# A change to a kernel

A Trainium2 kernel in raw Bass. Each change is traced through the code before it is run; then its result is given, and at the end why.

## The inputs

From the reference program:

~~~python
D_MODEL = 1024
BATCH = 1
SEQ = 1024
DEPTH = 1
D_ATT = D_MODEL // 2
D_SSM = D_MODEL - D_ATT
HEAD_DIM = 64
ATT_HEADS = D_ATT // HEAD_DIM
ATT_KV_HEADS = 2
GQA = ATT_HEADS // ATT_KV_HEADS
KV_DIM = ATT_KV_HEADS * HEAD_DIM
L_CMP = 32
CMP_STRIDE = 16
L_SLC = 64
TOP_N = 8
WIN = 256
QBLK = 128
FORCE_SCORE = 1.0e4
NEG_INF = -1.0e30
SSM_HEAD_DIM = 64
SSM_HEADS = D_SSM // SSM_HEAD_DIM
SSM_GROUPS = 2
HEADS_PER_GROUP = SSM_HEADS // SSM_GROUPS
D_STATE = 128
CONV_W = 4
SSD_CHUNK = 128
D_CONV = D_SSM + 2 * SSM_GROUPS * D_STATE
N_EGROUPS = 4
EXPERTS_PER_GROUP = 4
N_EXPERTS = N_EGROUPS * EXPERTS_PER_GROUP
TOP_K_INNER = 2
D_EXPERT = 256
SPLIT_SIZES = (D_ATT, KV_DIM, KV_DIM, KV_DIM, KV_DIM, KV_DIM, KV_DIM, ATT_HEADS * 3, D_SSM, D_CONV, SSM_HEADS)
D_IN = sum(SPLIT_SIZES)
EPS = 1e-6
kernel_name = "nsa_ssd_hymba_hiermoe_trunk"
~~~

The reference program's inputs, by name, type and shape:

~~~text
x: float32 [1, 1024, 1024]
attn_norm_w: float32 [1, 1024]
w_in: float32 [1, 1024, 2848]
q_norm_w: float32 [1, 64]
k_norm_w: float32 [1, 3, 64]
cmp_pe: float32 [1, 2, 32, 64]
cmp_w1: float32 [1, 2, 2048, 64]
cmp_w2: float32 [1, 2, 64, 64]
attn_out_norm_w: float32 [1, 512]
conv_w: float32 [1, 4, 1024]
conv_b: float32 [1, 1024]
dt_bias: float32 [1, 8]
A_log: float32 [1, 8]
D_skip: float32 [1, 8]
ssm_norm_w: float32 [1, 512]
w_out: float32 [1, 1024, 1024]
ffn_norm_w: float32 [1, 1024]
router_g_w: float32 [1, 1024, 4]
router_g_b: float32 [1, 4]
router_e_w: float32 [1, 1024, 16]
router_e_b: float32 [1, 16]
w_gate: float32 [1, 16, 1024, 256]
w_up: float32 [1, 16, 1024, 256]
w_down: float32 [1, 16, 256, 1024]
~~~

## The kernel

This version passes the check below. Parts that the changes do not touch are left out, as marked.

~~~python
from collections import namedtuple
from contextlib import ExitStack
import concourse.bass as bass
from concourse import mybir
F32 = mybir.dt.float32
BF16 = mybir.dt.bfloat16
I32 = mybir.dt.int32
ACT = mybir.ActivationFunctionType
ALU = mybir.AluOpType
AX = mybir.AxisListType
P = 128
D = 1024
S = 1024
NT = S // P
KD = D // P
HD = 64
NH = 8
NG = 2
GQ = NH // NG
BANK = 512
N_CMP = 63
N_BLK = 16
# ... lines 23 to 26 left out
D_CONV = 1024
N_STATE = 128
SH = 8
# ... lines 30 to 33 left out
N_EXP = 16
# ... lines 35 to 39 left out
NGATE = 24
# ... lines 41 to 44 left out
COL_Q = 0
COL_KV = 512
COL_GATE = COL_KV + 6 * 128
COL_Z = COL_GATE + NGATE
COL_X = COL_Z + D_SSM
COL_DT = COL_X + D_CONV
D_IN = COL_DT + SH
KVB = 256 + NGATE + SH
Z_HEAD = 4
def shape_constants():
# ... lines 55 to 60 left out
    def key_rows(pos, live):
        hot = (pos[None] // HD == np.arange(N_BLK)[:, None]).astype(np.float32)
        sel = hot * live
# ... lines 64 to 90 left out
    rows = np.stack([valid & ~forced, np.where(forced, 1.0e4, np.where(valid, 0.0, -1.0))]).astype(np.float32)
# ... lines 92 to 102 left out
class Names:
    def __init__(self, nc, stack):
        self.nc, self.stack = nc, stack
    def sb(self, name, shape, dt=F32):
        return self.stack.enter_context(self.nc.sbuf_tensor(name, shape, dt))
    def ps(self, name, shape, dt=F32):
        return self.stack.enter_context(self.nc.psum_tensor(name, shape, dt))
    def sem(self, name):
        return self.stack.enter_context(self.nc.semaphore(name))
class Order:
    def __init__(self, engine, sem):
        self.engine, self.sem, self.n = engine, sem, 0
    def mark(self, ins):
        self.n += 1
        ins.then_inc(self.sem, 1)
    def wait(self):
        self.engine.wait_ge(self.sem, self.n)
    def done(self, ins):
        self.mark(ins)
        self.wait()
def build(nc, A, C, out, last="merge"):
# ... lines 124 to 126 left out
        M = {}
# ... lines 128 to 135 left out
    M["ident"] = sb("ident", [P, P])
# ... lines 137 to 141 left out
    M["qkT"] = sb("qkT", [HD, 4])
# ... lines 143 to 146 left out
    M["gate_dt"] = sb("gate_dt", [P, NT, 32])
    M["big_u"] = sb("big_u", [P, KD * S])
    M["big_w"] = sb("big_w", [P, 2 * KD * BANK])
    ring = sb("ring_gate_up", [P, 3 * 4096 + NT * (S + 3)])
# ... lines 151 to 163 left out
    M["misc"] = sb("misc", [P, 3 * 1024])
    M["ones"] = sb("ones", [P, P])[:, :]
    M["ffn_rows"] = sb("ffn_rows", [P, D])[:, :]
    M["ps"] = N.ps("ps", [P, 8, BANK])
# ... lines 168 to 199 left out
        M[name] = view if dt == F32 else view.bitcast(dt)
# ... lines 201 to 227 left out
def transpose_queries(nc, M, u, half):
    c, g = u // NG, u % NG
    dst = M["Q"][0:HD, u % 4, :].rearrange("p (h q) -> p h q", h=GQ)
    src = M["qn"][:, c, g * GQ * HD:(g + 1) * GQ * HD].rearrange("p (h d) -> p h d", h=GQ)
    for i in (2 * half, 2 * half + 1):
        for j in range(HD // 32):
            last = nc.vector.transpose(dst[j * 32:(j + 1) * 32, :, i * 32:(i + 1) * 32],
                                       src[i * 32:(i + 1) * 32, :, j * 32:(j + 1) * 32])
    return last
def project(nc, N, M, A, C, out):
    sem = N.sem
# ... lines 239 to 250 stand in the diff
    ss_q, rs_q = small[:, 16:80], small[:, 80:144]
    ss_k, rs_k = small[:, 144:176], small[:, 176:208]
# ... lines 253 to 259 stand in the diff
    t_full = sem("transposes_full")
    t_free = sem("transposes_evacuated")
    m_full = sem("product_full")
    q_ready = sem("q_normed")
    m_free_act = sem("product_copied")
    vec_full, vec_done = sem("vectors_transposed"), sem("vectors_copied")
    sq_ready, ss_ready, rs_ready = sem("squares_ready"), sem("square_sums_ready"), sem("rstd_ready")
    kn_ready = sem("k_normed")
    conv_in, conv_out, conv_silu = sem("conv_in_ready"), sem("conv_sum_ready"), sem("conv_silu_done")
    ord_act, ord_dve, ord_pool = sem("scalar_order1"), sem("vector_order1"), sem("pool_order1")
    pads = sem("pads_set")
# ... lines 271 to 274 left out
    kvcT = M["kvcT"]
    cols_of = lambda v: slice(v * HD, (v + 1) * HD)
    hid = M["hid"][:, 0:NG * 64].rearrange("p (g n) -> p g n", g=NG)
    w2 = M["cmp_w2"][:, 0:HD]
    k_nat = M["sel_tmp"][0:N_CMP, 0:P].rearrange("p (g d) -> p g d", g=NG)
# ... lines 280 to 297 stand in the diff
        lo, hi = x_weights(p)
# ... lines 299 to 313 stand in the diff
            def load_x(c):
# ... lines 315 to 334 stand in the diff
                    sp.dma_start(v, w_in[:, 4 * i:4 * i + 4, col:col + 2 * P]).then_inc(s_wx[p], 16)
            load_x(0)
            sp.dma_start(ident[:, :], C["ident"]).then_inc(s_const, 16)
# ... lines 338 to 341 left out
            sp.dma_start(r[48:52, :], A["attn_out_norm_w"].rearrange("a (m p) -> (a m) p", p=P)).then_inc(s_rows, 16)
            sp.dma_start(r[52:56, :], A["ssm_norm_w"].rearrange("a (m p) -> (a m) p", p=P)).then_inc(s_rows, 16)
# ... lines 344 to 374 stand in the diff
            vc = M["v_cmp"].rearrange("p (g n) -> p g n", g=NG)
# ... lines 376 to 380 left out
            sp.dma_start(M["before"], C["before"].partition_broadcast(P)).then_inc(s_small, 16)
            sp.wait_ge(q_zeroed, 1)
            for u in range(4):
                sp.dma_start(M["Q"][ROW_SLOPE:ROW_SLOPE + 1, u, :],
                             C["slope_row"][:, (u % NG) * BANK:(u % NG + 1) * BANK]).then_inc(s_slopes, 16)
# ... lines 386 to 391 left out
        def _(pe):
            state = {"t": 0, "m": 0}
            def t_bank(n_ops):
                t = state["t"]
                if t >= 4:
                    pe.wait_ge(t_free, t - 3)
                state["t"] += 1
# ... lines 399 to 408 stand in the diff
                pe.wait_ge(xn_ready, c + 1)
                for j in range(2):
                    b = t_bank(4)
                    for i in range(4):
# ... lines 413 to 444 stand in the diff
                    pe.wait_ge(x_added, 3 * p)
                elif n in (2, 4, 5):
                    pe.wait_ge(x_copied, 4 * p + {2: 1, 4: 2, 5: 3}[n])
                elif n == 3:
# ... lines 449 to 458 stand in the diff
                last.then_inc(x_full, 1)
            pe.wait_ge(s_const, 16)
            pe.wait_ge(s_rows, 8 * 16)
            nc.tensor.transpose(ps[:, 4, 0:64], M["vec_rows"][:, :], ident[0:64, 0:64])
# ... lines 463 to 505 stand in the diff
                    pe.wait_ge(s_cmp, 48)
                    pe.wait_ge(c_read, 1)
                    for l in range(16):
                        for v in range(2):
                            nc.tensor.matmul(ps[cols_of(v), 1, 0:NG * N_CMP].rearrange("e (g n) -> e g n", g=NG),
                                             M["cmp_w1"][:, v, l, :],
                                             kvcT[:, 2 * v:2 * v + 2, 2 * l:2 * l + CSTR * (N_CMP - 1) + 1:CSTR],
# ... lines 513 to 532 left out
        def _(act):
            o = Order(act, ord_act)
            nc.scalar.preload_act_table_set("natural_log_exp_and_others")
            def rstd(ss, rs, n):
                o.done(nc.scalar.activation(rs, ss, ACT.Ln, scale=1.0 / n, bias=M["eps"][:, 0:1]))
                return nc.scalar.activation(rs, rs, ACT.Exp, scale=-0.5)
            def x_stats(c):
# ... lines 540 to 564 stand in the diff
            x_stats(1)
# ... lines 566 to 598 stand in the diff
                    act.wait_ge(c_read, 2)
                    nc.scalar.activation(hid[:, :, 0:N_CMP], ps[:, 1, 0:NG * N_CMP].rearrange("e (g n) -> e g n", g=NG),
                                         ACT.Silu, bias=M["pe_bias"][:, 0:1]).then_inc(c_hid, 1)
                if c == 2:
                    nc.scalar.preload_act_table_set("natural_log_exp_and_others")
                    act.wait_ge(c_read, 3)
                    nc.scalar.activation(k_sq, ps[0:N_CMP, 0, 0:P], ACT.Square).then_inc(c_sq, 1)
# ... lines 606 to 608 left out
        @block.gpsimd
# ... lines 610 to 627 stand in the diff
                nc.gpsimd.tensor_tensor(s2, s1, a11, sub).then_inc(x_sums, 1)
                nc.gpsimd.tensor_tensor(s3, a11, a21, sub).then_inc(x_sums, 1)
# ... lines 630 to 649 stand in the diff
        def _(dve):
            o = Order(dve, ord_dve)
            V_ATT, V_CONVW, V_CONVB = M["V_ATT"], M["V_CONVW"], M["V_CONVB"]
            state = {"t": 0}
# ... lines 654 to 660 stand in the diff
                dve.wait_ge(t_full, state["t"])
                return (state["t"] - 1) % 4
            def evacuate_u(c):
                for j in range(2):
                    b = next_t()
                    nc.vector.tensor_tensor(uT[:, 4 * j:4 * j + 4, c * P:(c + 1) * P],
# ... lines 667 to 681 stand in the diff
            o.done(nc.vector.tensor_scalar(qkT[:, 0:1], qkT[:, 0:1], HD ** -0.5, None, ALU.mult))
            nc.vector.tensor_scalar(qkT[:, 1:4], qkT[:, 1:4], qkT[:, 0:1], None, ALU.mult).then_inc(vec_done, 1)
            dve.wait_ge(vec_done, 1)
            normalise_x(0)
            for c in range(NT):
# ... lines 687 to 736 stand in the diff
                if m >= 2:
# ... lines 738 to 740 left out
                o.done(nc.vector.tensor_scalar(a, conv[:, m, 3:3 + S], w(3), vecT[:, V_CONVB + m:V_CONVB + m + 1],
# ... lines 742 to 744 left out
                nc.vector.scalar_tensor_tensor(a, conv[:, m, 0:S], w(0), a, ALU.mult, ALU.add).then_inc(conv_out, 1)
# ... lines 746 to 763 left out
            nc.vector.tensor_reduce(ss_c, k_sq.rearrange("p (g d) -> p g d", g=NG), AX.X, ALU.add).then_inc(c_ss, 1)
# ... lines 765 to 773 left out
CMP, WIN, SEL = range(3)
# ... lines 775 to 788 left out
def attend(nc, N, M, A, C, out, next_tensor, next_vector):
    sem = N.sem
    ps, ident, identb, Q, qn = M["ps"], M["ident"], M["identb"], M["Q"], M["qn"]
# ... lines 792 to 797 left out
    uT = M["big_u"][:, :].rearrange("p (k t) -> p k t", k=KD)
    w_z = M["big_w"][:, KD * BANK:].rearrange("p (k n) -> p k n", k=KD)
# ... lines 800 to 810 left out
    before = M["before"].rearrange("p (j i) -> p j i", j=N_BLK)
# ... lines 812 to 867 left out
    piece_at, done = {}, 0
# ... lines 869 to 885 left out
    def tensor(pe):
# ... lines 887 to 891 left out
        def scores(j):
# ... lines 893 to 904 left out
            for i, h in enumerate(heads):
# ... lines 906 to 913 left out
                for part in range(0, len(blocks), 4):
                    inner = blocks[part:part + 4]
                    bank = 2 * (j % 2) + (i if len(heads) > 1 else part // 4)
# ... lines 917 to 921 left out
                    far = br == WIN and inner[0] == c - 2
# ... lines 923 to 931 left out
        def transposes(j):
            pe.wait_ge(exp_done, j + 1)
            at = 0
            for k, blocks in enumerate(banks_of(j)):
                bank = transpose_bank(weights_use[banks_before[j] + k])
# ... lines 937 to 985 left out
    def scalar(act):
# ... lines 987 to 1010 left out
        def copy_weights(j):
            if j >= 2:
                act.wait_ge(pv_done, j - 1)
            for k, blocks in enumerate(banks_of(j)):
                act.wait_ge(wT_full, banks_before[j] + k + 1)
                n, w, use = blocks[0][3], len(blocks) * P, banks_before[j] + k
                nc.scalar.activation(weightsT(j)[0:n, k * BANK:k * BANK + w], ps[0:n, 4 + weights_use[use] % 2, 0:w],
                                     ACT.Copy).then_inc(wT_done[k], 1)
# ... lines 1019 to 1130 left out
                    o.done(nc.vector.tensor_tensor(part(0), M["gate_dt"][:, :, NGATE:],
                                                   head_rows[:, 0, :].unsqueeze(1).broadcast_to([P, NT, SH]), ALU.add))
# ... lines 1133 to 1153 left out
    sem = N.sem
    ps, ident, identb, conv, z, tri = M["ps"], M["ident"], M["identb"], M["conv"], M["z"], M["tri"]
# ... lines 1156 to 1165 left out
    junk = M["misc"][:, 2048:2048 + 256]
# ... lines 1167 to 1199 left out
        tok = slice(3 + c * P, 3 + (c + 1) * P)
# ... lines 1201 to 1307 left out
        rows = M["head_rows"]
# ... lines 1309 to 1374 left out
    sem = N.sem
    ps = M["ps"]
# ... lines 1377 to 1385 left out
    ring_gu, ring_d = M["ring_gu"], M["ring_d"]
# ... lines 1387 to 1396 left out
    ident = M["ident"]
# ... lines 1398 to 1403 left out
        last = engine.value_load(M["last_slot"], min_val=PAIRS // P, max_val=SLOTS - 1)
# ... lines 1405 to 1410 left out
        s_w = M["s_expert"]
# ... lines 1412 to 1593 left out
    sem = N.sem
    ps, ident = M["ps"], M["ident"]
# ... lines 1596 to 1614 left out
    before = before_.rearrange("p (j i) -> p j i", j=N_BLK)
# ... lines 1616 to 1633 left out
    (B11, B12), (B21, B22) = M["w_quarter"]
    T1, T2, T4 = M["w_sum"]
    T3 = B12
    PAIRS_T, N_PROD = NT // 2, 7
# ... lines 1638 to 1642 left out
        _, a12, a21, _ = quarters(p)
        rows = [o_att[:, 2 * p + i, :].rearrange("p (k t) -> p k t", k=4) for i in range(2)]
# ... lines 1645 to 1661 left out
    junk, ffn_rows = M["misc"][:, 2048:2048 + D], M["ffn_rows"]
# ... lines 1663 to 1668 left out
    o_full, h_added, rs_ready, hn_ready = sem("out_products"), sem("h_additions"), sem("h_rstd_ready"), sem("hn_ready")
# ... lines 1670 to 1677 left out
    w_in, w_full = sem("weight_operands"), sem("weight_table_full")
# ... lines 1679 to 1766 left out
            def product(p, n, k0=0, k1=4):
                a, b, c = sum_banks(p)
                a11, a12, _, a22 = quarters(p)
                s1, s2, s3, s4 = cat_sums(p)
                bank, left, right, starts = [(a, a11, B11, True), (b, a12, B21, True), (a, s2, T2, False), (c, s1, T1, True),
                                             (a, s3, T3, False), (c, s4, B22, False), (a, a22, T4, False)][n]
                if k0 == 0:
                    read = [None, 6, 1, 7, 3, 4, 5][n]
                    if p == 1 and n in (0, 1, 3):
                        pe.wait_ge(h_added, (3, 2, None, 4)[n])
                    elif n in (1, 3):
                        pe.wait_ge(h_added, so_far(p - 1) + read)
                    elif n >= 2:
                        pe.wait_ge(h_added, so_far(p) + read)
                    if n >= 2:
                        pe.wait_ge(summed, 4 * (p - 1) + [2, 1, 3, 4, 1][n - 2])
                        if p == 1:
                            pe.wait_ge(M["w_out_sums"], [2, 1, 3, 1, 4][n - 2])
                for k in range(k0, k1):
                    last = nc.tensor.matmul(ps[:, bank, :], left[:, k, :], right[:, k, :], start=(k == 0 and starts),
                                            stop=(k == 3), skip_group_check=True)
                if k1 == 4:
                    last.then_inc(o_full, 1)
# ... lines 1790 to 2228 left out
~~~

## The check

Each version is built for the chip and then run in the instruction-level simulator with its race detector on. The run must end, and the outputs must be finite and agree with the reference within bounds. A version can fail by a data race, a semaphore race, a deadlock, NaN or inf, wrong values, a read of memory that it has not written, or a refusal by the build. The simulator fills memory that was never written with NaN and refuses most reads of bytes that still belong to an earlier tile.

## Change 1, to the kernel above

~~~diff
--- before.py
+++ after.py
@@ -239,12 +239,12 @@
     x_in = M["misc"][:, 0:2048].rearrange("p (b n) -> p b n", b=2)
     xn1 = M["misc"][:, 2048:3072]
     uT = M["big_u"][:, :].rearrange("p (k t) -> p k t", k=KD)
-    wbuf = M["big_w"][:, :].rearrange("p (b k n) -> p b k n", b=2, k=KD)
     conv, z, qn = M["conv"], M["z"], M["qn"]
-    square = conv[:, 6, 3:3 + BANK]
-    junk = conv[:, 7, 3:3 + D]
+    z_rows = z[:, :, :].rearrange("p c n -> p (c n)")
     kc_nat = M["o_att"]
-    ks_nat = conv[:, 5, 3:3 + 256]
+    junk = z_rows[:, 0:D]
+    square = [z_rows[:, D:D + BANK], xn1[:, 0:BANK]]
+    ks_nat = [z_rows[:, 1536:1792], xn1[:, 512:768]]
     acc = M["misc"][:, 0:2048].rearrange("p (b n) -> p b n", b=2)
     small = M["small"]
     ss_x, rs_x = small[:, 0:8], small[:, 8:16]
@@ -253,7 +253,7 @@
     ps, ident, vecT, qkT = M["ps"], M["ident"], M["vecT"], M["qkT"]
     s_const, s_rows = sem("const_loaded"), sem("rows_loaded")
     s_x = [sem("x_loaded0"), sem("x_loaded1")]
-    s_w = [sem("w_loaded0"), sem("w_loaded1")]
+    s_wb, s_wq, s_wa, s_wz = sem("w_window_loaded"), sem("w_q_loaded"), sem("w_keys_loaded"), sem("w_z_loaded")
     s_krows = sem("key_rows_loaded")
     x_stat = sem("x_rstd_ready")
     xn_ready = sem("xn_ready")
@@ -280,18 +280,35 @@
     k_sq = M["sel_tmp"][0:N_CMP, P:2 * P]
     ss_c, rs_c = small[0:N_CMP, 208:210], small[0:N_CMP, 210:212]
     w_in = A["w_in"][0].rearrange("(k p) n -> p k n", p=P)
-    Q_, KVA, KVB, Z_ = range(4)
-    T_X, T_KV = 2 * NT, 2 * NT
-    N_PAIR, N_PROD = KD // 2, 7
-    w_of_pair = [[conv[:, 2 + i, 3:3 + D] for i in range(2)]] + \
+    turns = [("x", 0), ("x", 0)]
+    for c in range(NT):
+        turns += ([("x", c + 1)] * 2 if c + 1 < NT else []) + ([("window", c - 1)] if c else [])
+    turns += [("window", NT - 1)]
+    key_tiles = [c for p in range(NT // 2) for c in (p + NT // 2, p)]
+    for c in key_tiles:
+        turns += [("cmp", c), ("sel", c)]
+    def turn(kind, c):
+        return max(i + 1 for i, t in enumerate(turns) if t == (kind, c))
+    LAST_X, LAST_TURN = turn("x", NT - 1), len(turns)
+    N_TOK, N_PROD = NT // 2, 7
+    N_PAIR = N_TOK + KD // 2
+    conv_rows = M["ring_gu"][:, 3 * 4096:]
+    w_window = M["big_w"][:, KD * BANK:KD * BANK + KD * 288].rearrange("p (k n) -> p k n", k=KD)
+    w_q = M["big_w"][:, 0:KD * BANK].rearrange("p (k n) -> p k n", k=KD)
+    w_key = conv_rows[:, 0:KD * BANK].rearrange("p (k n) -> p k n", k=KD)
+    w_z = M["big_w"][:, KD * BANK:].rearrange("p (k n) -> p k n", k=KD)
+    w_of_pair = [[conv[:, 4 + i, 3:3 + D] for i in range(2)]] + \
         [[M["big_w"][:, (2 * b + i) * D:(2 * b + i + 1) * D] for i in range(2)] for b in (0, 1, 0)]
     x_weights = lambda p: [v.rearrange("p (k n) -> p k n", k=4) for v in w_of_pair[p]]
     u_half = [[uT[:, 4 * i:4 * i + 4, j * BANK:(j + 1) * BANK] for j in range(2)] for i in range(2)]
     (B11, B12), (B21, B22) = u_half
     halves = lambda v: [v[:, i * 2048:(i + 1) * 2048].rearrange("p (k n) -> p k n", k=4) for i in range(2)]
     T1, T2 = halves(M["big_w"][:, KD * BANK:])
-    T3, T4 = halves(z[:, :, :].rearrange("p c n -> p (c n)"))
-    sums_even = xn1
+    T4, T3 = halves(z_rows)
+    quarter = lambda v: v.rearrange("p (k n) -> p k n", k=4)
+    Q1, Q2, Q3 = quarter(conv_rows[:, 4108:6156]), quarter(conv_rows[:, 6162:8210]), w_key[:, 0:4, :]
+    Q4 = quarter(M["misc"][:, 0:2048])
+    sums_even = {0: conv[:, 6, 3:3 + D], 2: xn1}
     sums_odd = M["o_att"][:, :, :].rearrange("p c n -> p (c n)")[:, 3064:3064 + D]
     x_banks = lambda p: [(4, 5, 6), (5, 6, 4), (6, 4, 5)][p % 3]
     def w_quarters(p):
@@ -299,15 +316,15 @@
         return lo[:, :, 0:P], hi[:, :, 0:P], lo[:, :, P:2 * P], hi[:, :, P:2 * P]
     def w_sums(p):
         _, a12, a21, _ = w_quarters(p)
-        rows = sums_odd if p % 2 else sums_even
+        rows = sums_odd if p % 2 else sums_even[p]
         s1, s2 = (rows[:, i * BANK:(i + 1) * BANK].rearrange("p (k n) -> p k n", k=4) for i in range(2))
         return s1, s2, a21, a12
     def conv_half(m, half):
         return conv[:, m, 3 + half * BANK:3 + (half + 1) * BANK]
-    s_wx = [sem(f"x_weights_loaded{p}") for p in range(N_PAIR)]
-    u_sums, x_sums = sem("u_sums"), sem("x_weight_sums")
+    s_wx = [sem(f"x_weights_loaded{p}") for p in range(KD // 2)]
+    u_sums, q_sums, x_sums = sem("u_sums"), sem("q_weight_sums"), sem("x_weight_sums")
     x_full, x_copied, x_added = sem("x_products"), sem("x_sums_copied"), sem("x_sums_added")
-    z_bank = lambda c: (7, 5, 6, 4)[c]
+    z_bank = lambda c: (7, 6, 4, 5)[c]
     with nc.Block() as block:
         @block.sync
         def _(sp):
@@ -315,20 +332,8 @@
                 if c >= 2:
                     sp.wait_ge(xn_ready, c - 1)
                 sp.dma_start(x_in[:, c % 2, :], A["x"][0, c * P:(c + 1) * P, :]).then_inc(s_x[c % 2], 16)
-            def load_w(n):
-                b = n % 2
-                if n == KVB:
-                    sp.wait_ge(m_full, NT)
-                    sp.dma_start(wbuf[:, b, :, 0:280],
-                                 w_in[:, :, COL_KV + 512:COL_Z]).then_inc(s_w[b], 16)
-                    sp.dma_start(wbuf[:, b, :, 280:288], w_in[:, :, COL_DT:D_IN]).then_inc(s_w[b], 16)
-                    return
-                if n == Z_:
-                    sp.wait_ge(x_full, N_PROD * (N_PAIR - 1) + 4)
-                col = {Q_: COL_Q, KVA: COL_KV, Z_: COL_Z}[n]
-                for h in range(2):
-                    sp.dma_start(wbuf[:, b, 4 * h:4 * h + 4, :],
-                                 w_in[:, 4 * h:4 * h + 4, col:col + BANK]).then_inc(s_w[b], 16)
+            def load_half(dst, col, h, loaded):
+                sp.dma_start(dst[:, 4 * h:4 * h + 4, :], w_in[:, 4 * h:4 * h + 4, col:col + BANK]).then_inc(loaded, 16)
             def load_x_weights(p):
                 col = COL_X + 2 * p * P
                 for i, v in enumerate(x_weights(p)):
@@ -344,31 +349,40 @@
             sp.dma_start(r[56:64, :], A["ffn_norm_w"].rearrange("a (m p) -> (a m) p", p=P)).then_inc(s_rows, 16)
             sp.dma_start(M["qk_rows"][0:1, :], A["q_norm_w"]).then_inc(s_rows, 16)
             sp.dma_start(M["qk_rows"][1:4, :], A["k_norm_w"][0]).then_inc(s_rows, 16)
+            sp.dma_start(w_window[:, :, 280:288], w_in[:, :, COL_DT:D_IN]).then_inc(s_wb, 16)
+            for h in range(2):
+                sp.dma_start(w_window[:, 4 * h:4 * h + 4, 0:280],
+                             w_in[:, 4 * h:4 * h + 4, COL_KV + 512:COL_Z]).then_inc(s_wb, 16)
             load_x(1)
-            load_w(Q_)
-            load_w(KVA)
             for c in range(2, NT):
                 load_x(c)
+                if 2 <= c < 6:
+                    h = c % 2
+                    if c < 4:
+                        load_half(w_key, COL_KV, h, s_wa)
+                    else:
+                        load_half(w_q, COL_Q, h, s_wq)
             for i, name in enumerate(("dt_bias", "A_log", "D_skip")):
                 sp.dma_start(M["head_rows"][:, i, :], A[name][0].partition_broadcast(P)).then_inc(s_krows, 16)
             sp.dma_start(M["tri"][:, :], C["tri"]).then_inc(s_krows, 16)
             for g in range(NG):
                 sp.dma_start(M["k_sel"][64:KR, g, :], C["key_rows_sel"]).then_inc(s_krows, 16)
                 sp.dma_start(M["k_win"][64:KR, g, :], C["key_rows_win"]).then_inc(s_krows, 16)
+            sp.wait_ge(x_full, N_PROD * (N_TOK - 1) + 4)
             load_x_weights(0)
-            load_w(KVB)
-            sp.wait_ge(t_free, T_X + 2 * NT)
+            load_x_weights(1)
+            load_x_weights(2)
+            sp.wait_ge(t_free, LAST_TURN)
             for v in range(2):
                 sp.dma_start(M["cmp_w1"][:, v], A["cmp_w1"][0, v].rearrange("(l p) e -> p l e", p=P)).then_inc(s_cmp, 16)
             sp.dma_start(M["stage_masks"], C["masks"].rearrange("p a b -> p (a b)")).then_inc(s_stage, 16)
             sp.dma_start(M["stage_cmp"], C["mask_cmp"].rearrange("p a b -> p (a b)")).then_inc(s_stage, 16)
             sp.dma_start(M["kvcT"][64:P, :, 0:S - 1], M["kvcT"][0:HD, :, 1:S]).then_inc(s_cmp, 16)
-            sp.wait_ge(m_full, 3 * NT)
-            load_x_weights(1)
-            load_x_weights(2)
-            sp.wait_ge(x_full, 2 * N_PROD)
+            sp.wait_ge(x_full, N_PROD * (N_TOK + 2))
             load_x_weights(3)
-            load_w(Z_)
+            sp.wait_ge(x_full, N_PROD * (N_PAIR - 1) + 4)
+            for h in range(2):
+                load_half(w_z, COL_Z, h, s_wz)
             sp.wait_ge(x_full, N_PAIR * N_PROD)
             sp.dma_start(M["cmp_w2"][:, 0:HD], A["cmp_w2"][0].rearrange("v d e -> (v d) e")).then_inc(s_small, 16)
             sp.dma_start(M["pe_rows"][0:32, :], A["cmp_pe"][0].rearrange("v (l i) d -> (v l) (i d)", i=2)).then_inc(s_small, 16)
@@ -399,10 +413,8 @@
                 return t % 4
             def m_bank():
                 m = state["m"]
-                if m >= 4 + NT:
-                    pe.wait_ge(kn_ready, m - 3 - NT)
-                elif m >= 4:
-                    pe.wait_ge(q_ready, m - 3)
+                if m >= 4:
+                    pe.wait_ge(kn_ready, m - 3)
                 state["m"] += 1
                 return 4 + m % 4
             def transpose_x(c):
@@ -413,32 +425,25 @@
                         k = 4 * j + i
                         last = nc.tensor.transpose(ps[:, b, i * P:(i + 1) * P], xn1[:, k * P:(k + 1) * P], ident[:, :])
                     last.then_inc(t_full, 1)
-            def chunk_loaded(n):
-                pe.wait_ge(s_w[n % 2], 32 * (n // 2 + 1))
-            def product_natural(n, c, width):
-                if n == Z_:
-                    b = z_bank(c)
-                    if c == 3:
-                        pe.wait_ge(x_copied, 4 * N_PAIR)
-                    elif c >= 1:
-                        pe.wait_ge(x_added, 3 * N_PAIR)
-                else:
-                    b = m_bank()
+            def product_natural(b, w, c, width):
                 for k in range(KD):
-                    last = nc.tensor.matmul(ps[:, b, 0:width], uT[:, k, c * P:(c + 1) * P], wbuf[:, n % 2, k, 0:width],
+                    last = nc.tensor.matmul(ps[:, b, 0:width], uT[:, k, c * P:(c + 1) * P], w[:, k, 0:width],
                                             start=(k == 0), stop=(k == KD - 1))
                 last.then_inc(m_full, 1)
-                return last
-            def product_channels(p, n):
+            def product(p, n):
                 a, b, c = x_banks(p)
-                a11, a12, _, a22 = w_quarters(p)
-                s1, s2, s3, s4 = w_sums(p)
-                bank, left, right, starts = [(a, a11, B11, True), (b, a12, B21, True), (a, s2, T2, False), (c, s1, T1, True),
-                                             (a, s3, T3, False), (c, s4, B22, False), (a, a22, T4, False)][n]
-                if n == 0:
-                    pe.wait_ge(s_wx[p], 32)
+                if p < N_TOK:
+                    tok = lambda v: v[:, :, p * P:(p + 1) * P]
+                    operands = [(tok(B11), w_q[:, 0:4, :]), (tok(B21), w_q[:, 4:8, :]), (tok(T2), Q2), (tok(T1), Q1),
+                                (tok(T3), Q3), (tok(B22), Q4), (tok(T4), w_key[:, 4:8, :])]
+                else:
+                    a11, a12, _, a22 = w_quarters(p - N_TOK)
+                    s1, s2, s3, s4 = w_sums(p - N_TOK)
+                    operands = [(a11, B11), (a12, B21), (s2, T2), (s1, T1), (s3, T3), (s4, B22), (a22, T4)]
+                left, right = operands[n]
+                bank, starts = (a, b, a, c, a, c, a)[n], n in (0, 1, 3)
                 if p == 0 and n in (0, 1, 3):
-                    pe.wait_ge(kn_ready, 2 * NT - 3 + (0, 1, None, 2)[n])
+                    pe.wait_ge(kn_ready, NT - 3 + (0, 1, None, 2)[n])
                 elif n == 0:
                     pe.wait_ge(x_added, 3 * (p - 1) + 1)
                 elif n == 1:
@@ -449,10 +454,17 @@
                     pe.wait_ge(x_copied, 4 * p)
                 else:
                     pe.wait_ge(x_added, 3 * p + 2)
-                if n >= 2:
-                    pe.wait_ge(x_sums, 4 * p + [2, 1, 3, 4, 1][n - 2])
-                    if p == 0:
+                if p == 0:
+                    if n == 0:
+                        pe.wait_ge(s_wq, 32)
+                    if n >= 2:
+                        pe.wait_ge(q_sums, [2, 1, 3, 4, 1][n - 2])
                         pe.wait_ge(u_sums, [3, 2, 1, 1, 4][n - 2])
+                elif p >= N_TOK:
+                    if n == 0:
+                        pe.wait_ge(s_wx[p - N_TOK], 32)
+                    if n >= 2:
+                        pe.wait_ge(x_sums, 4 * (p - N_TOK) + [2, 1, 3, 4, 1][n - 2])
                 for k in range(4):
                     last = nc.tensor.matmul(ps[:, bank, :], left[:, k, :], right[:, k, :], start=(k == 0 and starts),
                                             stop=(k == 3), skip_group_check=True)
@@ -463,43 +475,51 @@
             nc.tensor.transpose(ps[0:HD, 4, 64:68], M["qk_rows"][:, :], ident[0:4, 0:4]).then_inc(vec_full, 1)
             transpose_x(0)
             pe.wait_ge(vec_done, 1)
-            chunk_loaded(Q_)
+            pe.wait_ge(s_wb, 48)
+            def transpose_window(c):
+                pe.wait_ge(kn_ready, c + 1)
+                b = t_bank(2)
+                for g in range(NG):
+                    last = nc.tensor.transpose(ps[0:HD, b, g * P:(g + 1) * P],
+                                               ks_nat[0][:, (c % 2) * P + g * HD:(c % 2) * P + (g + 1) * HD], ident[:, :])
+                last.then_inc(t_full, 1)
+            def transpose_keys(c):
+                i = key_tiles.index(c)
+                pe.wait_ge(kn_ready, NT + i + 1)
+                b = t_bank(4)
+                for j in range(4):
+                    last = nc.tensor.transpose(ps[0:HD, b, j * P:(j + 1) * P], kc_nat[:, c, j * HD:(j + 1) * HD], ident[:, :])
+                last.then_inc(t_full, 1)
+                b = t_bank(2)
+                for g in range(NG):
+                    last = nc.tensor.transpose(ps[0:HD, b, g * P:(g + 1) * P],
+                                               ks_nat[1][:, (i % 2) * P + g * HD:(i % 2) * P + (g + 1) * HD], ident[:, :])
+                last.then_inc(t_full, 1)
             for c in range(NT):
                 if c + 1 < NT:
                     transpose_x(c + 1)
-                pe.wait_ge(t_free, 2 * (c + 1))
-                product_natural(Q_, c, BANK)
-            def transpose_kv(i):
-                c = i % NT
-                pe.wait_ge(kn_ready, i + 1)
-                if i < NT:
-                    b = t_bank(4)
-                    for j in range(4):
-                        last = nc.tensor.transpose(ps[0:HD, b, j * P:(j + 1) * P],
-                                                   kc_nat[:, i, j * HD:(j + 1) * HD], ident[:, :])
-                    last.then_inc(t_full, 1)
-                b = t_bank(2)
-                for g in range(NG):
-                    last = nc.tensor.transpose(ps[0:HD, b, g * P:(g + 1) * P],
-                                               ks_nat[:, (i % 2) * P + g * HD:(i % 2) * P + (g + 1) * HD], ident[:, :])
-                last.then_inc(t_full, 1)
-            for i in range(2 * NT):
-                n = KVA if i < NT else KVB
-                if i % NT == 0:
-                    chunk_loaded(n)
-                product_natural(n, i % NT, BANK if n == KVA else 288)
-                if i >= 1:
-                    transpose_kv(i - 1)
+                pe.wait_ge(t_free, turn("x", c))
+                product_natural(m_bank(), w_window, c, 288)
+                if c >= 1:
+                    transpose_window(c - 1)
             for p in range(N_PAIR):
                 for n in range(N_PROD):
-                    product_channels(p, n)
+                    product(p, n)
                     if p == 0 and n == 0:
-                        transpose_kv(2 * NT - 1)
-            chunk_loaded(Z_)
+                        transpose_window(NT - 1)
+                    if 1 <= p <= N_TOK and n == 1:
+                        transpose_keys(p - 1)
+                    if p < N_TOK and n == 5:
+                        transpose_keys(p + N_TOK)
+            pe.wait_ge(s_wz, 32)
             for c in range(Z_HEAD):
-                product_natural(Z_, c, BANK)
+                if c == 3:
+                    pe.wait_ge(x_copied, 4 * N_PAIR)
+                elif c >= 1:
+                    pe.wait_ge(x_added, 3 * N_PAIR)
+                product_natural(z_bank(c), w_z, c, BANK)
                 if c == 0:
-                    pe.wait_ge(t_free, T_X + 3 * NT)
+                    pe.wait_ge(t_free, LAST_TURN)
                     pe.wait_ge(s_small, 8 * 16)
                     nc.tensor.transpose(ps[:, 0, 0:32], M["pe_rows"][0:32, :], ident[0:32, 0:32]).then_inc(c_full, 1)
                 if c == 1:
@@ -540,25 +560,25 @@
                 act.wait_ge(s_x[c % 2], 16 * (c // 2 + 1))
                 o.done(nc.scalar.activation(junk, x_in[:, c % 2, :], ACT.Square, accum_out=ss_x[:, c:c + 1]))
                 rstd(ss_x[:, c:c + 1], rs_x[:, c:c + 1], D).then_inc(x_stat, 1)
-            def q_stats(c):
+            def window_part(c):
+                b = 4 + c % 4
                 act.wait_ge(m_full, c + 1)
-                nc.scalar.activation(square, ps[:, 4 + c % 4, :], ACT.Square).then_inc(sq_ready, 1)
+                nc.scalar.activation(square[0][:, 0:P], ps[:, b, 0:P], ACT.Square).then_inc(sq_ready, 1)
+                o.mark(nc.scalar.activation(M["v_win"][:, c, :, 0:HD],
+                                            ps[:, b, P:2 * P].rearrange("p (g d) -> p g d", g=NG), ACT.Copy))
+                o.mark(nc.scalar.activation(M["gate_dt"][:, c, :], ps[:, b, 256:288], ACT.Copy))
                 act.wait_ge(ss_ready, c + 1)
+                rstd(ss_k[:, 2 * c:2 * c + 2], rs_k[:, 2 * c:2 * c + 2], HD).then_inc(rs_ready, 1)
+            def q_stats(c, event):
+                nc.scalar.activation(square[1], qn[:, c, :], ACT.Square).then_inc(sq_ready, 1)
+                act.wait_ge(ss_ready, event)
                 rstd(ss_q[:, 8 * c:8 * c + 8], rs_q[:, 8 * c:8 * c + 8], HD).then_inc(rs_ready, 1)
-            def kv_part(i):
-                c, b = i % NT, 4 + i % 4
-                act.wait_ge(m_full, NT + i + 1)
-                if i < NT:
-                    nc.scalar.activation(square[:, 0:P], ps[:, b, 256:384], ACT.Square).then_inc(sq_ready, 1)
-                    o.mark(nc.scalar.activation(kc_nat[:, c, 0:256], ps[:, b, 0:256], ACT.Copy))
-                    o.mark(nc.scalar.activation(M["v_sel"][:, c, :, 0:HD],
-                                                ps[:, b, 384:512].rearrange("p (g d) -> p g d", g=NG), ACT.Copy))
-                else:
-                    nc.scalar.activation(square[:, 0:P], ps[:, b, 0:P], ACT.Square).then_inc(sq_ready, 1)
-                    o.mark(nc.scalar.activation(M["v_win"][:, c, :, 0:HD],
-                                                ps[:, b, P:2 * P].rearrange("p (g d) -> p g d", g=NG), ACT.Copy))
-                    o.mark(nc.scalar.activation(M["gate_dt"][:, c, :], ps[:, b, 256:288], ACT.Copy))
-                act.wait_ge(ss_ready, NT + i + 1)
+            def key_stats(c, event):
+                nc.scalar.activation(square[1][:, 0:P], kc_nat[:, c, 256:384], ACT.Square).then_inc(sq_ready, 1)
+                o.mark(nc.scalar.activation(M["v_sel"][:, c, :, 0:HD],
+                                            kc_nat[:, c, 384:512].rearrange("p (g d) -> p g d", g=NG), ACT.Copy))
+                act.wait_ge(ss_ready, event)
+                i = NT + c
                 rstd(ss_k[:, 2 * i:2 * i + 2], rs_k[:, 2 * i:2 * i + 2], HD).then_inc(rs_ready, 1)
             act.wait_ge(pads, 1)
             x_stats(0)
@@ -566,33 +586,43 @@
             for c in range(NT):
                 if c + 2 < NT:
                     x_stats(c + 2)
-                q_stats(c)
-            for i in range(2 * NT):
-                kv_part(i)
+                window_part(c)
+            def part_copy(p, n, dst, bank):
+                act.wait_ge(x_full, N_PROD * p + n + 1)
+                nc.scalar.activation(dst, ps[:, bank, :], ACT.Copy).then_inc(x_copied, 1)
+            for p in range(N_TOK):
+                a, b, s = x_banks(p)
+                near, far, event = p, p + N_TOK, NT + 4 * p
+                part_copy(p, 0, qn[:, near, :], a)
+                act.wait_ge(x_added, 3 * p + 1)
+                q_stats(near, event + 1)
+                part_copy(p, 2, qn[:, far, :], a)
+                part_copy(p, 3, kc_nat[:, far, :], s)
+                act.wait_ge(x_added, 3 * p + 2)
+                key_stats(far, event + 2)
+                act.wait_ge(x_added, 3 * p + 3)
+                q_stats(far, event + 3)
+                part_copy(p, 6, kc_nat[:, near, :], a)
+                act.wait_ge(x_copied, 4 * p + 4)
+                key_stats(near, event + 4)
             nc.scalar.preload_act_table(ACT.Silu)
             def silu(m):
                 act.wait_ge(conv_out, m + 1)
                 nc.scalar.activation(conv[:, m, 3:3 + S], acc[:, m % 2, :], ACT.Silu).then_inc(conv_silu, 1)
-            def x_copy(p, n, m, half, bank):
-                act.wait_ge(x_full, N_PROD * p + n + 1)
-                nc.scalar.activation(conv_half(m, half), ps[:, bank, :], ACT.Copy).then_inc(x_copied, 1)
-            act.wait_ge(kn_ready, 2 * NT)
-            for p in range(N_PAIR):
+            for p in range(N_TOK, N_PAIR):
                 a, b, s = x_banks(p)
-                lo, hi = 2 * p, 2 * p + 1
-                x_copy(p, 0, lo, 0, a)
-                if p >= 1:
+                lo, hi = 2 * (p - N_TOK), 2 * (p - N_TOK) + 1
+                part_copy(p, 0, conv_half(lo, 0), a)
+                if lo >= 2:
                     silu(lo - 2)
                     silu(hi - 2)
-                x_copy(p, 2, lo, 1, a)
-                if p == 2:
-                    act.wait_ge(t_free, T_X + 2 * NT + NT)
-                x_copy(p, 3, hi, 1, s)
-                x_copy(p, 6, hi, 0, a)
+                part_copy(p, 2, conv_half(lo, 1), a)
+                part_copy(p, 3, conv_half(hi, 1), s)
+                part_copy(p, 6, conv_half(hi, 0), a)
             silu(KD - 2)
             silu(KD - 1)
             for c in range(Z_HEAD):
-                act.wait_ge(m_full, 3 * NT + c + 1)
+                act.wait_ge(m_full, NT + c + 1)
                 nc.scalar.activation(z[:, c, :], ps[:, z_bank(c), :], ACT.Silu if c + 1 < Z_HEAD else ACT.Copy)\
                     .then_inc(m_free_act, 1)
                 if c == 1:
@@ -610,18 +640,18 @@
         def _(pool):
             nc.gpsimd.memset(M["ones"], 1.0)
             nc.gpsimd.memset(M["eps"][:, :], EPS).then_inc(pads, 1)
-            nc.gpsimd.memset(conv[:, :, 0:3], 0.0).then_inc(pads, 1)
             nc.gpsimd.memset(M["v_sel"][:, :, :, HD:HD + 1], 1.0).then_inc(pads, 1)
             nc.gpsimd.memset(M["v_win"][:, :, :, HD:HD + 1], 1.0).then_inc(pads, 1)
-            o = Order(pool, u_sums)
             sub, add = ALU.subtract, ALU.add
             def sums_of_weights(p):
                 a11, _, a21, a22 = w_quarters(p)
                 s1, s2, s3, _ = w_sums(p)
-                if p == 1:
-                    pool.wait_ge(t_free, T_X + 2 * NT)
-                elif p >= 2:
-                    pool.wait_ge(x_full, N_PROD * (p - 2) + 4)
+                if p == 0:
+                    pool.wait_ge(x_full, N_PROD * (N_TOK - 1) + 4)
+                elif p == 1:
+                    pool.wait_ge(t_free, LAST_TURN)
+                else:
+                    pool.wait_ge(x_full, N_PROD * (N_TOK + p - 2) + 4)
                 pool.wait_ge(s_wx[p], 32)
                 nc.gpsimd.tensor_tensor(s1, a21, a22, add).then_inc(x_sums, 1)
                 pool.wait_ge(x_sums, 4 * p + 1)
@@ -630,20 +660,30 @@
             def last_sum(p):
                 _, a12, _, _ = w_quarters(p)
                 _, s2, _, s4 = w_sums(p)
-                pool.wait_ge(x_full, N_PROD * p + 2)
+                pool.wait_ge(x_full, N_PROD * (N_TOK + p) + 2)
                 pool.wait_ge(x_sums, 4 * p + 3)
                 nc.gpsimd.tensor_tensor(s4, a12, s2, sub).then_inc(x_sums, 1)
-            pool.wait_ge(t_free, T_X)
-            o.mark(nc.gpsimd.tensor_tensor(T3, B22, B12, sub))
-            sums_of_weights(0)
-            pool.wait_ge(m_full, 2 * NT)
-            o.done(nc.gpsimd.tensor_tensor(T1, B12, B11, sub))
-            o.done(nc.gpsimd.tensor_tensor(T2, B22, T1, sub))
-            o.mark(nc.gpsimd.tensor_tensor(T4, B21, T2, sub))
-            for p in range(N_PAIR):
+            def by_rows(order, dst, a, b, op):
+                for k in range(4):
+                    last = nc.gpsimd.tensor_tensor(dst[:, k, :], a[:, k, :], b[:, k, :], op)
+                order.done(last)
+            q_order = Order(pool, q_sums)
+            pool.wait_ge(s_wa, 32)
+            by_rows(q_order, Q1, w_key[:, 0:4, :], w_key[:, 4:8, :], add)
+            pool.wait_ge(s_wq, 32)
+            by_rows(q_order, Q2, Q1, w_q[:, 0:4, :], sub)
+            pool.wait_ge(u_sums, 3)
+            by_rows(q_order, Q3, w_q[:, 0:4, :], w_key[:, 0:4, :], sub)
+            by_rows(q_order, Q4, w_q[:, 4:8, :], Q2, sub)
+            pool.wait_ge(t_free, turn("window", NT - 1))
+            for k in range(4):
+                last = nc.gpsimd.tensor_tensor(T4[:, k, :], B21[:, k, :], T2[:, k, :], sub)
+            last.then_inc(u_sums, 1)
+            pool.wait_ge(x_full, N_PROD * N_TOK)
+            nc.gpsimd.memset(conv[:, :, 0:3], 0.0).then_inc(pads, 1)
+            for p in range(KD // 2):
+                sums_of_weights(p)
                 last_sum(p)
-                if p + 1 < N_PAIR:
-                    sums_of_weights(p + 1)
             pool.wait_ge(conv_silu, KD)
             nc.gpsimd.memset(M["misc"][64:P, 0:2048], 0.0).then_inc(q_zeroed, 1)
         @block.vector
@@ -654,7 +694,7 @@
             def normalise_x(c):
                 dve.wait_ge(x_stat, c + 1)
                 if c >= 1:
-                    dve.wait_ge(t_full, 2 * c)
+                    dve.wait_ge(t_full, turn("x", c - 1))
                 nc.vector.tensor_scalar(xn1, x_in[:, c % 2, :], rs_x[:, c:c + 1], None, ALU.mult).then_inc(xn_ready, 1)
             def next_t():
                 state["t"] += 1
@@ -667,15 +707,46 @@
                                             ps[:, b, :].rearrange("p (k t) -> p k t", k=4),
                                             vecT[:, V_ATT + 4 * j:V_ATT + 4 * j + 4].unsqueeze(2).broadcast_to([P, 4, P]),
                                             ALU.mult).then_inc(t_free, 1)
-            def q_norm(c):
-                dve.wait_ge(sq_ready, c + 1)
-                nc.vector.tensor_reduce(ss_q[:, 8 * c:8 * c + 8], square.rearrange("p (h d) -> p h d", h=NH),
+            def q_norm(c, event):
+                dve.wait_ge(sq_ready, event)
+                nc.vector.tensor_reduce(ss_q[:, 8 * c:8 * c + 8], square[1].rearrange("p (h d) -> p h d", h=NH),
                                         AX.X, ALU.add).then_inc(ss_ready, 1)
-                dve.wait_ge(rs_ready, c + 1)
-                nc.vector.tensor_tensor(qn[:, c, :].rearrange("p (h d) -> p h d", h=NH),
-                                        ps[:, 4 + c % 4, :].rearrange("p (h d) -> p h d", h=NH),
-                                        rs_q[:, 8 * c:8 * c + 8].unsqueeze(2).broadcast_to([P, NH, HD]),
+                dve.wait_ge(rs_ready, event)
+                rows = qn[:, c, :].rearrange("p (h d) -> p h d", h=NH)
+                nc.vector.tensor_tensor(rows, rows, rs_q[:, 8 * c:8 * c + 8].unsqueeze(2).broadcast_to([P, NH, HD]),
                                         ALU.mult).then_inc(q_ready, 1)
+            def key_norm(i, j, event, src, before):
+                w = 0 if event <= NT else 1
+                dve.wait_ge(sq_ready, event)
+                nc.vector.tensor_reduce(ss_k[:, 2 * i:2 * i + 2], square[w][:, 0:P].rearrange("p (h d) -> p h d", h=NG),
+                                        AX.X, ALU.add).then_inc(ss_ready, 1)
+                dve.wait_ge(rs_ready, event)
+                if before:
+                    dve.wait_ge(t_full, before)
+                nc.vector.tensor_tensor(ks_nat[w][:, (j % 2) * P:(j % 2) * P + P].rearrange("p (h d) -> p h d", h=NG),
+                                        src.rearrange("p (h d) -> p h d", h=NG),
+                                        rs_k[:, 2 * i:2 * i + 2].unsqueeze(2).broadcast_to([P, NG, HD]),
+                                        ALU.mult).then_inc(kn_ready, 1)
+            def window_norm(c):
+                key_norm(c, c, c + 1, ps[:, 4 + c % 4, 0:P], turn("window", c - 2) if c >= 2 else 0)
+            def select_norm(c, event):
+                j = key_tiles.index(c)
+                key_norm(NT + c, j, event, kc_nat[:, c, 256:384], turn("sel", key_tiles[j - 2]) if j >= 2 else 0)
+            def evacuate_keys(dst, w, c):
+                b = next_t()
+                nc.vector.tensor_scalar(dst[0:HD, :, c * P:(c + 1) * P],
+                                        ps[0:HD, b, 0:2 * P].rearrange("p (g t) -> p g t", g=NG),
+                                        qkT[:, w:w + 1], None, ALU.mult).then_inc(t_free, 1)
+            def evacuate_cmp_sel(c):
+                b = next_t()
+                nc.vector.tensor_copy(M["kvcT"][0:HD, :, c * P:(c + 1) * P],
+                                      ps[0:HD, b, :].rearrange("p (j t) -> p j t", j=4)).then_inc(t_free, 1)
+                evacuate_keys(M["k_sel"], 2, c)
+            u_order = Order(dve, u_sums)
+            def u_sum(dst, a, b):
+                for k in range(4):
+                    last = nc.vector.tensor_tensor(dst[:, k, :], a[:, k, :], b[:, k, :], ALU.subtract)
+                u_order.done(last)
             dve.wait_ge(vec_full, 1)
             o.mark(nc.vector.tensor_copy(vecT[:, :], ps[:, 4, 0:64]))
             o.done(nc.vector.tensor_copy(qkT[:, :], ps[0:HD, 4, 64:68]))
@@ -687,50 +758,45 @@
                 if c + 1 < NT:
                     normalise_x(c + 1)
                 evacuate_u(c)
+                if c >= 2:
+                    evacuate_keys(M["k_win"], 3, c - 2)
                 if c >= 1:
-                    q_norm(c - 1)
-            q_norm(NT - 1)
-            def k_norm(i):
-                b = 4 + i % 4
-                dve.wait_ge(sq_ready, NT + i + 1)
-                nc.vector.tensor_reduce(ss_k[:, 2 * i:2 * i + 2], square[:, 0:P].rearrange("p (h d) -> p h d", h=NG),
-                                        AX.X, ALU.add).then_inc(ss_ready, 1)
-                dve.wait_ge(rs_ready, NT + i + 1)
-                col = 256 if i < NT else 0
-                if i >= 2:
-                    dve.wait_ge(t_full, T_X + (2 * (i - 1) if i - 1 <= NT else 2 * NT + (i - 1 - NT)))
-                nc.vector.tensor_tensor(ks_nat[:, (i % 2) * P:(i % 2) * P + P].rearrange("p (h d) -> p h d", h=NG),
-                                        ps[:, b, col:col + P].rearrange("p (h d) -> p h d", h=NG),
-                                        rs_k[:, 2 * i:2 * i + 2].unsqueeze(2).broadcast_to([P, NG, HD]),
-                                        ALU.mult).then_inc(kn_ready, 1)
-            def evacuate_kv(i):
-                c = i % NT
-                if i < NT:
-                    b = next_t()
-                    nc.vector.tensor_copy(M["kvcT"][0:HD, :, c * P:(c + 1) * P],
-                                          ps[0:HD, b, :].rearrange("p (j t) -> p j t", j=4)).then_inc(t_free, 1)
-                b = next_t()
-                dst, w = (M["k_sel"], 2) if i < NT else (M["k_win"], 3)
-                nc.vector.tensor_scalar(dst[0:HD, :, c * P:(c + 1) * P],
-                                        ps[0:HD, b, 0:2 * P].rearrange("p (g t) -> p g t", g=NG),
-                                        qkT[:, w:w + 1], None, ALU.mult).then_inc(t_free, 1)
-            for i in range(2 * NT):
-                k_norm(i)
-                if i >= 1:
-                    evacuate_kv(i - 1)
-            evacuate_kv(2 * NT - 1)
-            dve.wait_ge(pads, 4)
-            def x_add(p, n, m, half, bank, copies):
+                    window_norm(c - 1)
+            dve.wait_ge(t_free, LAST_X)
+            u_sum(T3, B22, B12)
+            evacuate_keys(M["k_win"], 3, NT - 2)
+            dve.wait_ge(m_full, NT)
+            u_sum(T1, B12, B11)
+            u_sum(T2, B22, T1)
+            window_norm(NT - 1)
+            evacuate_keys(M["k_win"], 3, NT - 1)
+            def part_add(p, n, dst, bank, copies):
                 dve.wait_ge(x_copied, 4 * p + copies)
                 dve.wait_ge(x_full, N_PROD * p + n + 1)
-                v = conv_half(m, half)
-                nc.vector.tensor_tensor(v, ps[:, bank, :], v, ALU.add).then_inc(x_added, 1)
+                nc.vector.tensor_tensor(dst, ps[:, bank, :], dst, ALU.add).then_inc(x_added, 1)
+            for p in range(N_TOK):
+                a, b, s = x_banks(p)
+                near, far, event = p, p + N_TOK, NT + 4 * p
+                part_add(p, 1, qn[:, near, :], b, 1)
+                q_norm(near, event + 1)
+                if p >= 1:
+                    evacuate_cmp_sel(near - 1)
+                part_add(p, 4, kc_nat[:, far, :], a, 3)
+                select_norm(far, event + 2)
+                part_add(p, 5, qn[:, far, :], s, 2)
+                q_norm(far, event + 3)
+                evacuate_cmp_sel(far)
+                select_norm(near, event + 4)
             for m in range(KD):
-                p, (a, b, s) = m // 2, x_banks(m // 2)
+                p = N_TOK + m // 2
+                a, b, s = x_banks(p)
                 if m % 2 == 0:
-                    x_add(p, 1, m, 0, b, 1)
-                    x_add(p, 4, m + 1, 1, a, 3)
-                    x_add(p, 5, m, 1, s, 2)
+                    part_add(p, 1, conv_half(m, 0), b, 1)
+                    if m == 0:
+                        evacuate_cmp_sel(N_TOK - 1)
+                        dve.wait_ge(pads, 4)
+                    part_add(p, 4, conv_half(m + 1, 1), a, 3)
+                    part_add(p, 5, conv_half(m, 1), s, 2)
                     dve.wait_ge(x_added, 3 * p + 3)
                 else:
                     dve.wait_ge(x_copied, 4 * p + 4)
~~~

### Trace

1. The hunks, in order.
- Views: `junk`, `square[0]` and `ks_nat[0]` go to `z_rows`. `square[1]` and `ks_nat[1]` go to `xn1`.
- Semaphores: `s_w` becomes `s_wb`, `s_wq`, `s_wa`, `s_wz`.
- Tables: `turns`, `key_tiles`, `w_window`, `w_q`, `w_key`, Q1–Q4. T3 and T4 swap halves. `sums_even` becomes a dict, `q_sums` is new, and `z_bank` becomes (7,6,4,5).
- SP: new loads and waits.
- PE: window products first, then 4 token passes and 4 channel passes through one `product`, with key transposes in between.
- ScalarE: `window_part`, `q_stats`, `key_stats`, `part_copy`.
- Pool: `by_rows` sums, T4, and a later pad memset.
- VectorE: T3, T1, T2, in-place q norm, `key_norm`, new evacuation order.

2. Space. Conv rows have a stride of 1027 columns. `w_key` takes conv_rows 0:4096 (rows 0–3), Q1 takes 4108:6156 (rows 4,5), Q2 takes 6162:8210 (rows 6,7), and 8216 exist. `w_q` is big_w 0:4096. `w_window` is 4096:6400. T1 is 4096:6144 and T2 is 6144:8192. T4 is z 0:2048, over junk, square[0] and ks_nat[0]. T3 is 2048:4096. The definition of `M["ring_gu"]` is left out.

3. Do the turns match? PE issues x0,x0,x1,x1, then x2,x2,window0, and so on, ending with window6 and, after product (0,0), window7. That makes 24. VectorE evacuates x2 and then window0 at c=2, x7 and then window5 at c=7, then 6 and 7. Same order. Keys on PE: tile 4 (p=0,n=5), 0 (p=1,n=1), 5, 1, 6, 2, 7, then 3 (p=4,n=1). VectorE: tile 4 in p=0, then 0 and 5 in p=1, and last tile 3 at m=0. This equals `key_tiles`, and LAST_TURN is 40.

4. Can the t banks deadlock? x3 uses t=7,8 and waits for t_free 4,5. Turn 5 is x2, evacuated after `normalise_x(3)`, which needs only x_stat 4 and x2's transposes. Tile 5 uses t=28,29 and waits for 25,26, tile 4's evacuation in p=0. Tile 3 uses 38,39 and waits for 35,36. No cycle.

5. Window phase. Product c=4 reuses bank 4 after kn_ready 1. Are ScalarE's `v_win` and `gate_dt` reads of that bank done by then? They are `o.mark`ed, and the `o.done` in `rstd` waits for the whole count before rs_ready and hence kn_ready. Loads: s_wb gets 3×16=48, as waited. `x_stats(c+2)` needs xn_ready c+1, which comes from VectorE's iteration c-1. ks_nat[0] slot c%2 is rewritten after `turn("window", c-2)`.

6. Window to products. p=0 takes banks 4,5,6, last used by window 4,5,6, and waits for kn_ready 5,6,7. T1 and T2 overwrite `w_window` after `m_full` 8. T3 waits for t_free LAST_X. T4 overwrites square[0] and ks_nat[0], and Pool waits for `turn("window", NT - 1)`=24, after window 7 was normed, transposed and evacuated. The u_sums increments 1,2,3 come from VectorE. Pool's fourth follows its wait for 3, so no increments mix.

7. Algebra. A11=w_q low, A12=w_q high, A21=w_key low, A22=w_key high. Q1=A21+A22, Q2=Q1-A11, Q3=A11-A21, Q4=A12-Q2. T1=B12-B11, T2=B22-T1, T3=B22-B12, T4=B21-T2. Near q is P1+P2 (copy n=0, add n=1). Far q copies P1+P6 and adds P5+P3 (n=5). The far key copies P5 and adds P1+P6+P7 (n=4). The near key copies the complete n=6 sum. All four are right. The waits q_sums [2,1,3,4,1] and u_sums [3,2,1,1,4] cover Q2/T2, Q1/T1, Q3/T3, Q4/B22 and A22/T4. Q3 replaces w_key low in place after Q1's `order.done`. Q4 overwrites x_in after u_sums 3, which lies behind `normalise_x(7)`.

8. Is only the last row of `by_rows` marked? Each Q7 core takes instructions in turn, and the last completes only when all eight are done (the Trainium skill's GPSIMD Engine Reference), so all rows have landed. The next sum waits on it. `u_sum` on VectorE likewise, strict FIFO.

9. Token handshakes, p=0. ScalarE copies n=0. VectorE adds n=1 (x_added 1). `q_stats` is event 9, then copies n=2,3. VectorE adds n=4 (x_added 2), and `key_stats(4)` is event 10. VectorE adds n=5 (3), `q_stats(4)` is 11, and copy 6 with `key_stats(0)` is 12. VectorE's norms run 9,10,11,12, with kn_ready 9 for tile 4 and 10 for tile 0. Does VectorE's evacuation of tile 4 block copy 6? PE transposes tile 4 before n=6, needing kn_ready 9 only, already given. No cycle. square[1] is rewritten only after the former ss_ready. At p=3 the events are 21 to 24.

10. Banks across passes. p=1 has (5,6,4): n=0 waits for x_added 1, n=1 for 3, n=3 for x_copied 4. These release 5, 6 and 4. p=7 has 7%3=1, so (5,6,4). z uses 7, then 6 and 4 after x_added 24, then 5 after x_copied 32. This fits.

11. Is the `v_sel` read of kc_nat ordered before sums_odd overwrites o_att? The read is marked, `rstd` waits for it, and then come kn_ready, transpose and t_free 40, for which Pool waits at p=1. The stage DMAs wait for 40 too.

12. Token to channel. SP waits for x_full 25, product (3,3) complete. Q1, w_q low and w_q high are then no longer read, so conv rows 4,5 and big_w 0:4096 may be loaded. The pad memset waits for 28, so w_key is dead, and ScalarE writes conv row 0 only after 29. conv[6] for sums_even[0] comes after Q2's last read. VectorE waits for pads 4 before conv, and the four increments match. sums_even[2] in xn1 waits for x_full 32, with t_free 40 already met.

13. Channel end. Pair 3's weights reuse pair 1's after x_full 42. w_z over T1/T2 waits for 53, product (7,3). s_wz is 32. z[:, 0:4] is written after m_full 9 and up, behind T4's last read. ss_k/rs_k columns stay within 144:208. acc overwrites Q4 after p=4's products.

14. Removed waits. ScalarE's `act.wait_ge(kn_ready, 2 * NT)` and the p==2 t_free wait guarded square and ks_nat in conv, which no longer live there. q_ready has no waiter in the printed lines. The later queries are read on VectorE, after self-waits such as x_added.

15. Numbers. q and keys now get the seven-product rounding in fp32. Near-ties in block selection could move, but the added error is small.

16. No fault was found. The riskiest new access is Pool's T4 over square[0] and ks_nat[0], closed by `pool.wait_ge(t_free, turn("window", NT - 1))`. The remaining risk is hidden aliasing in the left-out views, or selection ties. The forecast is a pass.

Verdict before the run: it passes the check (chance of passing: 83 in 100).

### Result

The version passed the check.

## Why change 1 passed

A near version failed with a data race:

~~~text
RaceCondition: Single-core race (core 0)
WRITE(ring_gate_up) without proper synchronization with prior op READ(ring_gate_up) which is DVE instruction #62, but this WRITE is only synchronized with DVE instructions through #61.
Prior Instruction I-1352 : DVE TensorReduce wait:S[squares_ready]>=8 out=[dt.float32@small_set+158:[[512, 128], [1, 2]]] in=[dt.float32@ring_gate_up_set+1024:[[20504, 128], [64, 2], [1, 64]]] op=AluOpType.add axis=AxisListType.X  update:S[square_sums_ready]++1
[cut]
~~~

From that version to this one:

~~~diff
--- before.py
+++ after.py
@@ -676,4 +676,5 @@
             by_rows(q_order, Q3, w_q[:, 0:4, :], w_key[:, 0:4, :], sub)
             by_rows(q_order, Q4, w_q[:, 4:8, :], Q2, sub)
+            pool.wait_ge(t_free, turn("window", NT - 1))
             for k in range(4):
                 last = nc.gpsimd.tensor_tensor(T4[:, k, :], B21[:, k, :], T2[:, k, :], sub)
~~~

The tightest place is Pool's T4. It fills `z_rows` 0:2048, where `junk`, `square[0]` (1024:1536) and `ks_nat[0]` (1536:1792) live during the window phase. `pool.wait_ge(u_sums, 3)` proves T2 finished, but VectorE issues `window_norm(NT - 1)` after `u_sum(T2, B22, T1)`, so it does not cover that norm.

`pool.wait_ge(t_free, turn("window", NT - 1))` does. The turn is 24, incremented by `evacuate_keys(M["k_win"], 3, NT - 1)`, which follows the norm's reduce and waits for PE's transpose of `ks_nat[0]`.

The near version lacks only this line. Its message names a VectorE reduce at `ring_gate_up_set+1024`, waiting for `squares_ready` 8. That is window 7's reduce of `square[0]`. The message cuts off the writer's identity; likely it is Pool's T4 row k=2, columns 1024:1536. The write was synchronised with VectorE only through #61, one short of the reduce, #62.

The rule comes from the code and the message: within a Block, reuse of bytes by another engine needs a wait for a semaphore incremented after their last reader. The Trainium skill's architecture page says engines synchronise only through semaphores.

On a chip. No chip run of this version is shown, and a pass in the simulator leaves that open.

The trace in hindsight. The forecast was right. Step 6 decided it, and step 16 named the same line.

Step 13 is loose: "acc overwrites Q4 after p=4's products". For m=0 the printed waits reach `x_added` 15, hence `x_full` 34, which covers n=5 but not n=6 (35). Q4's last read is in p=3, so the reuse stays ordered.

The recounted turns (24, 40), bank waits and `x_full` thresholds (25, 28, 32, 42, 53) hold. The message's +1024 agrees with step 2's place for `square[0]`.

Step 14 rested partly on left-out readers of the queries, and step 15's selection ties were a guess; the pass settles both for the checker's inputs only.

To carry over. When scratch shares bytes with a later operand written by another engine, list its last readers in issue order and check that the writer's wait counts an increment made after them, not merely one that proves the operand's own inputs ready.
